# A change to a kernel

A Trainium2 kernel in raw Bass. Each change is traced through the code before it is run; then its result is given, and at the end why.

## The inputs

From the reference program:

~~~python
D_MODEL = 1024
BATCH = 1
SEQ = 256
DEPTH = 2
ATTN_HEADS = 8
ATTN_HEAD_DIM = 64
ATTN_V_DIM = 2 * ATTN_HEAD_DIM
ATTN_WIDTH = ATTN_HEADS * ATTN_V_DIM
Q_BLOCK = 128
NUM_BUCKETS = 32
MAX_DISTANCE = 128
SSM_INNER = 2 * D_MODEL
SSM_HEAD_DIM = 64
SSM_HEADS = SSM_INNER // SSM_HEAD_DIM
SSM_GROUPS = 4
SSM_STATE = 128
SSM_CONV = 5
SSM_CHUNK = 128
SSM_CONV_CH = SSM_INNER + 2 * SSM_GROUPS * SSM_STATE
MOE_GROUPS = 4
MOE_EXPERTS_PER_GROUP = 8
MOE_EXPERTS = MOE_GROUPS * MOE_EXPERTS_PER_GROUP
MOE_TOPK = 2
MOE_FF = 512
MOE_BLOCK = 128
Q_COLS = ATTN_HEADS * 2 * ATTN_HEAD_DIM
K_COLS = ATTN_HEADS * 2 * ATTN_HEAD_DIM
V_COLS = ATTN_WIDTH
Z_COLS = SSM_INNER
XBC_COLS = SSM_CONV_CH
DT_COLS = 2 * SSM_HEADS
GATE_COLS = D_MODEL
SPLITS = list(np.cumsum([Q_COLS, K_COLS, V_COLS, Z_COLS, XBC_COLS, DT_COLS, GATE_COLS]))
IN_COLS = Q_COLS + K_COLS + V_COLS + Z_COLS + XBC_COLS + DT_COLS + 2 * GATE_COLS
RMS_EPS = 1e-6
_drawn_inputs = setup_inputs
def setup_inputs(seed: int = 0) -> dict:
    key = jax.random.key(seed)
    ks = jax.random.split(key, 26)
    f32 = jnp.float32
    L = DEPTH
    def nrm(k, shape, scale):
        return jax.random.normal(k, shape, f32) * scale
    dt0 = jnp.exp(jax.random.uniform(ks[9], (L, 2, SSM_HEADS), f32, math.log(1e-3), math.log(1e-1)))
    return {
        "x": nrm(ks[0], (BATCH, SEQ, D_MODEL), 1.0),
        "norm1_g": 1.0 + nrm(ks[1], (L, D_MODEL), 0.02),
        "w_in": nrm(ks[2], (L, D_MODEL, IN_COLS), D_MODEL ** -0.5),
        "qk_norm_g": 1.0 + nrm(ks[3], (L, 2, ATTN_HEAD_DIM), 0.02),
        "lambda_qk": nrm(ks[4], (L, 4, ATTN_HEAD_DIM), 0.1),
        "attn_head_norm_g": 1.0 + nrm(ks[5], (L, ATTN_V_DIM), 0.02),
        "rel_bias": nrm(ks[6], (NUM_BUCKETS, ATTN_HEADS), 0.5),
        "conv_w": nrm(ks[7], (L, SSM_CONV, SSM_CONV_CH), SSM_CONV ** -0.5),
        "conv_b": nrm(ks[8], (L, SSM_CONV_CH), 0.02),
        "dt_bias": dt0 + jnp.log(-jnp.expm1(-dt0)),
        "a_log": jnp.log(jax.random.uniform(ks[10], (L, 2, SSM_HEADS), f32, 1.0, 16.0)),
        "d_skip": 1.0 + nrm(ks[11], (L, SSM_HEADS), 0.1),
        "ssm_norm_g": 1.0 + nrm(ks[12], (L, SSM_INNER), 0.02),
        "w_attn_out": nrm(ks[13], (L, ATTN_WIDTH, D_MODEL), ATTN_WIDTH ** -0.5),
        "w_ssm_out": nrm(ks[14], (L, SSM_INNER, D_MODEL), SSM_INNER ** -0.5),
        "w_out": nrm(ks[15], (L, D_MODEL, D_MODEL), D_MODEL ** -0.5),
        "norm2_g": 1.0 + nrm(ks[16], (L, D_MODEL), 0.02),
        "w_router_group": nrm(ks[17], (L, D_MODEL, MOE_GROUPS), D_MODEL ** -0.5),
        "b_router_group": nrm(ks[18], (L, MOE_GROUPS), 0.01),
        "w_router_expert": nrm(ks[19], (L, D_MODEL, MOE_EXPERTS), D_MODEL ** -0.5),
        "b_router_expert": nrm(ks[20], (L, MOE_EXPERTS), 0.01),
        "w_exp_gate": nrm(ks[21], (L, MOE_EXPERTS, D_MODEL, MOE_FF), D_MODEL ** -0.5),
        "w_exp_up": nrm(ks[22], (L, MOE_EXPERTS, D_MODEL, MOE_FF), D_MODEL ** -0.5),
        "w_exp_down": nrm(ks[23], (L, MOE_EXPERTS, MOE_FF, D_MODEL), MOE_FF ** -0.5),
    }
def setup_inputs(seed=0):
    import zlib
    import numpy as np
    out = dict(_drawn_inputs(seed))
    spreads = {}
    factors = {'b_router_group': 3.927}
    for name, (base, spread) in spreads.items():
        noise = np.random.default_rng([zlib.crc32(name.encode()), seed]).standard_normal(out[name].shape)
        drawn = base * np.exp(spread * noise) if base else spread * noise
        out[name] = jnp.asarray(drawn.astype(out[name].dtype))
    for name, factor in factors.items():
        out[name] = (out[name] * factor).astype(out[name].dtype)
    return out
~~~

## The kernel

This version passes the check below. Parts that the changes do not touch are left out, as marked.

~~~python
from contextlib import ExitStack
import numpy as np
import concourse.bass as bass
from concourse import mybir
F32 = mybir.dt.float32
F32R = mybir.dt.float32r
BF16 = mybir.dt.bfloat16
I32 = mybir.dt.int32
ALU = mybir.AluOpType
ACT = mybir.ActivationFunctionType
AX = mybir.AxisListType.X
P = 128
D = 1024
DEPTH = 2
TT = 2
KD = D // P
COLS = 512
HEADS, HD = 8, 64
SSM_HEADS, SSM_GROUPS, STATE = 32, 4, 128
# ... lines 20 to 22 left out
EXPERTS, GROUPS, PER_GROUP, FF = 32, 4, 8, 512
CAP = 64
PAIRS = PER_GROUP // 2
ALL_PAIRS = EXPERTS // 2
HALF = 4 * 64
QUARTERS = 4
HALVES = EXPERTS // 4
PASSES = TT * P // CAP
BUCKETS = 32
# ... lines 32 to 40 stand in the diff
FB = XB + 6
CHUNKS = 8
HIGHS = 4
SLOT = KD * COLS
# ... lines 45 to 48 left out
XT = INNER // P
# ... lines 50 to 52 left out
UNITS_SCAN = TT * SSM_GROUPS
# ... lines 54 to 66 left out
def bucket_onehot():
    width = 2 * TT * P
    oh = np.zeros((BUCKETS, width), np.float32)
    for j in range(width - 1):
        oh[int(bucket(np.array(TT * P - 1 - j))), j] = 1.0
    return oh
# ... lines 73 to 81 stand in the diff
        f += [(("p", b, t), (2 * b + t) % 4) for t in range(TT)]
        if 1 <= b <= 4:
# ... lines 84 to 111 left out
        for name, _, k in feed(i):
# ... lines 113 to 126 left out
        f += [(("wo", n, t), n + 2 * t) for t in range(TT)]
    f += [(("h2", k), 4 + k % 4) for k in range(KD)]
# ... lines 129 to 144 stand in the diff
    f += [("x", 4 * b + 3) for b in range(CT // 4)]
    f += [("v1", 0, 1), ("ga", 0, 1), ("gm", 0, 1), ("ga", 1, 1), ("gm", 1, 1)]
    f += [(name, n, 1) for name in ("ws", "wa") for n in range(2) for _ in range(2 if name == "ws" else 1)]
# ... lines 148 to 171 left out
    for key, bank in fills:
# ... lines 173 to 180 left out
class Phase:
    def __init__(self, layer, unit=None, group=None):
        self.layer, self.unit, self.group = layer, unit, group
        self.made = {}
    def plan(self, key):
        return (MIX_PLAN if self.unit is None else UNIT_PLAN)[key]
class Signal:
    def __init__(self, sem, mixer, unit, step=1, credit=0):
        self.sem, self.mixer, self.unit, self.step, self.credit = sem, mixer, unit, step, credit
    def at(self, ph, k):
        v = k * self.step + self.credit
        if ph.unit is not None:
            return self.sem, v + ph.unit * (self.unit * self.step)
        return self.sem, v + ph.layer * (self.mixer * self.step)
    def up(self, ph):
        ph.made[self] = ph.made.get(self, 0) + 1
        return self.sem, self.step
    def made(self, ph):
        return self.at(ph, ph.made[self])
def encoder(nc, x, columns, shared, w_router, w_dt, w_mix, rel_bias, w_exp_gate, w_exp_up, w_exp_down, out):
# ... lines 201 to 204 left out
    with ExitStack() as ctx:
        def sb(name, shape, dt=F32):
            return ctx.enter_context(nc.sbuf_tensor(name, shape, dt))
        def sig(name, mixer, unit, step=1, credit=0):
            return Signal(ctx.enter_context(nc.semaphore(name)), mixer, unit, step, credit)
# ... lines 210 to 216 stand in the diff
        top = [0]
        def region(words):
            at = top[0]
            top[0] += words
            return at
        def view(at, *shape, dt=F32):
            n = int(np.prod(shape))
            views[0] += 1
            v = nc.alloc_sbuf_tensor_at(f"view{views[0]}", [P, n], dt, offset=at_bytes + 4 * at)[:, :]
            if len(shape) == 2:
# ... lines 227 to 232 stand in the diff
        slot_at += [r_h, r_bt]
        X = view(region(2 * D), TT, D)
        r_xn = region(2 * D)
        r_q, r_k, r_v = region(2 * D), region(2 * D), region(2 * D)
        slot_at.append(r_q)
        slot8 = [view(a, KD, COLS) for a in slot_at]
        slot4 = [view(a, FF // P, D) for a in slot_at]
# ... lines 240 to 243 left out
        BCT = view(slot_at[5], BC, TT * P)
# ... lines 245 to 258 left out
        r_x = region(4 * D)
        Xtok = view(r_x, TT, INNER)
        ymTh, ymTl = (view(r, XT, TT * P, dt=F32R) for r in (r_x, slot_at[5]))
# ... lines 262 to 268 stand in the diff
        sq = view(r_w, 2 * D)
        acc = view(r_w, 3, TT * P)
# ... lines 271 to 274 left out
        ga0, gm0 = (view(r_g + i * 1024, TT, COLS) for i in range(2))
        sga, sgm = ([view(r + n * 1024, TT, COLS) for n in range(2)] for r in (r_v, r_w))
        junk = view(r_q, 2 * D)
# ... lines 278 to 296 stand in the diff
        pick = sb("pick", [3 * SSM_HEADS, SSM_HEADS], BF16)
        tri = sb("tri", [P, 2, P])
        tris = sb("tris", [P, P], BF16)
# ... lines 300 to 314 left out
        o_rb = o_d + SSM_HEADS
        o_lq = o_rb + GROUPS + EXPERTS
        bc_dt, bc_al, bc_d, bc_rb = (bc[:, a:b] for a, b in ((0, o_al), (o_al, o_d), (o_d, o_rb), (o_rb, o_lq)))
# ... lines 318 to 325 stand in the diff
        tmp = [Mt[:, i * 128:(i + 1) * 128].rearrange("p (a b) -> p a b", b=64) for i in range(8)]
        rt = view(r_rt, 8 * TT * EXPERTS).rearrange("p (a t e) -> p a t e", t=TT, e=EXPERTS)
        Xd = view(r_rt, COLS)
# ... lines 329 to 334 left out
        gw = sb("gw", [P, TT, EXPERTS])
        sb_logit = sb("logit", [P, TT, GROUPS + EXPERTS])
        flag = sb("flag", [P, 1], I32)
        gcol = sb("gcol", [P, 1])
# ... lines 339 to 342 left out
        loaded = [sig(f"loaded{s}", ring_loads[s] + sum(parts_of(n) for n in range(ORDER.index(s), 6 * ALL_PAIRS, SLOTS)), 0,
# ... lines 344 to 354 left out
        over_yeh = in_layers("over_yeh", 0, 2 * PAIRS)
# ... lines 356 to 369 left out
        soft = sig("soft", 5, 0)
        softa = sig("softa", 7, 0)
# ... lines 372 to 397 left out
        gw_ready = sig("gw_ready", 1, 0)
        yeh_ready = sig("yeh_ready", 2 * ALL_PAIRS, 0)
# ... lines 400 to 415 left out
        def fill(ph, *key):
            bank, n = ph.plan(key)
            sem_ = fills(ph)[bank].up(ph)
            assert ph.made[fills(ph)[bank]] == n, key
            return sem_
        def full(ph, *key):
            bank, n = ph.plan(key)
            return fills(ph)[bank].at(ph, n)
        def before(ph, *key):
            bank, n = ph.plan(key)
            return fills(ph)[bank].at(ph, n - 1)
        def free(ph, *key):
            bank, n = ph.plan(key)
            return drains(ph)[bank].at(ph, n - 1)
        def drain(ph, *key):
            bank, _ = ph.plan(key)
            return drains(ph)[bank].up(ph)
        def out_of(ph, *key):
            bank, n = ph.plan(key)
            return drains(ph)[bank].at(ph, n)
# ... lines 436 to 441 stand in the diff
        def all_passed(eng, of, ph):
            for b in range(8):
                eng.wait_ge(*of[b].at(ph, of[b].mixer if ph.unit is None else of[b].unit))
            eng.sem_inc(s_anchor, 1)
        def bank(ph, *key):
            return PS[:, ph.plan(key)[0], :]
# ... lines 448 to 458 left out
        def ds(i, n):
            return bass.ds(i, n) if not isinstance(i, int) else slice(i, i + n)
# ... lines 461 to 466 left out
        def _(sp):
# ... lines 468 to 473 left out
            def vectors(l, ph):
                def lr(a):
                    return a[ds(l, 1)]
                for dst, src in (
                    (bc[:, :], lr(shared).to_broadcast([P, SHARED])),
# ... lines 479 to 484 stand in the diff
                ph = Phase(l)
                def lr(a):
                    return a[ds(l, 1)]
                blocks = [w_mix[ds(l * BLOCKS + b, 1)].rearrange("a p f -> p (a f)") for b in range(BLOCKS)]
# ... lines 489 to 494 stand in the diff
                def load_part(n, part, parts, signal=None):
                    slot, width = ORDER[n % SLOTS], SLOT // parts
                    cols = slice(part * width, (part + 1) * width)
                    src = (w_exp_gate, w_exp_up, w_exp_down)[n % 6 // 2][ds(l * EXPERTS + 2 * (n // 6) + n % 2, 1)]
                    to = (slot4 if n % 6 // 2 == 2 else slot8)[slot]
                    sp.dma_start(to.rearrange("p k f -> p (k f)")[:, cols], src.rearrange("a p f -> p (a f)")[:, cols]
                                 ).then_inc(*(signal or loaded[slot]).up(ph))
                def used(n):
                    j, kind = n // 6, n % 6 // 2
                    return full(ph, *(("g", j), ("u", j), ("y2", j, 1))[kind])
                for i, src in enumerate(blocks):
# ... lines 506 to 508 left out
                    elif i - RING in (FB + 5, FB + 7):
                        sp.wait_ge(*chunk_used.at(ph, CHUNK_USE[(i - RING + 1) * CHUNKS - 1]))
                    else:
                        sp.wait_ge(*full(ph, *BLOCK_USE[i - RING]))
# ... lines 513 to 518 stand in the diff
                        sp.dma_start(BT, bass.AP(table_dram.tensor, 0, [[1, P], [WIN, HEADS], [1, 384]])
                                     ).then_inc(*bt_in.up(ph))
                    if i == FB + 5:
                        sp.wait_ge(*out_of(ph, "sc", ATT - 1))
                        sp.wait_ge(*full(ph, "y", UNITS_SCAN - 1))
# ... lines 524 to 537 left out
                load(0, 2, 1)
                load(1, 0, 0)
                sp.wait_ge(*full(ph, "wo", 0, 1))
# ... lines 541 to 546 stand in the diff
                        load_part(n, part, 4)
                for part in range(2):
# ... lines 549 to 551 left out
                for n in range(SLOTS + 4, 6 * ALL_PAIRS - 4):
                    sp.wait_ge(*used(n - SLOTS))
# ... lines 554 to 580 left out
            def up(ph, j, s):
                sp.dma_start(slot8[s].rearrange("p k f -> p (k f)"), w_exp_up[expert(ph, j, s)].rearrange("a p f -> p (a f)")
                             ).then_inc(*over_loaded[ph.layer][s].up(ph))
# ... lines 584 to 596 left out
            def unit(ph):
# ... lines 598 to 602 left out
            rows = out.rearrange("b (t p) d -> p (b t) d", p=P)
# ... lines 604 to 610 left out
        def _(pe):
# ... lines 612 to 656 left out
            def layer(l):
# ... lines 658 to 720 left out
                for c in range(CT + 3):
# ... lines 722 to 735 left out
                    if 0 <= e < XT + SSM_GROUPS:
                        src = us[:, e % 3, :] if e < XT else BCT[:, e - XT, :]
# ... lines 738 to 764 left out
                def scores(i):
# ... lines 766 to 769 left out
                    for m in range(2):
                        rows = slice(m * HD, (m + 1) * HD)
# ... lines 772 to 915 left out
                with pe.If(over > 0):
# ... lines 917 to 920 left out
                    all_passed(pe, over_drained[l], Phase(l, UNITS - 1))
            def scatter(ph, j, t):
                for n in range(2):
                    pe.wait_ge(*out_of(ph, "y2", j, n))
                    pe.wait_ge(*out_of(ph, "G", j))
                    pe.wait_ge(*free(ph, "s", j, t, n))
                    o, pick_t = bank(ph, "s", j, t, n), Gm[:, t * P:(t + 1) * P]
# ... lines 928 to 933 stand in the diff
                    if i == 0:
                        pe.wait_ge(*S_ready.at(ph, h + 1))
                    pe.wait_ge(*free(ph, *key))
                    for k in (2 * i, 2 * i + 1):
                        for t in range(TT):
                            for part in (XNh, XNl):
                                ins = pe.matmul(bank(ph, *key)[:, (k % 2) * HALF:(k % 2 + 1) * HALF],
                                                part[:, t, k * P:(k + 1) * P], S2[h % 2][:, t, :],
                                                start=(t == 0 and part is XNh), stop=(t == TT - 1 and part is XNl))
                    ins.then_inc(*fill(ph, *key))
# ... lines 944 to 952 left out
                for i in range(4):
                    pe.wait_ge(*free(ph, "xg", 0, i))
# ... lines 955 to 958 left out
                    first_gather(i, 0, XNl)
# ... lines 960 to 965 stand in the diff
                        last_up = kind == 1 and j == ALL_PAIRS - 1
                        if not last_up:
                            pe.wait_ge(*here(ph, j, kind, 0))
                            pe.wait_ge(*here(ph, j, kind, 1))
                        pe.wait_ge(*free(ph, name, j))
                        for k in range(KD):
                            if kind == 0 and j % 2 == 0 and k % 2 == 0:
                                pe.wait_ge(*out_of(ph, "xg", h, k // 2))
                            if last_up and k % 2 == 0:
# ... lines 975 to 1012 stand in the diff
                    if j < ALL_PAIRS - 1:
                        for e in range(2):
                            pe.wait_ge(*here(ph, j, 2, e))
                        for n in range(2):
# ... lines 1017 to 1022 stand in the diff
                        for k in range(FF // P):
                            pe.wait_ge(*tail_loaded[1][k].at(ph, 2))
                            for n in range(2):
                                down(n, k)
                    if j == ALL_PAIRS // 2:
# ... lines 1028 to 1035 stand in the diff
                for k in range(KD):
                    pe.wait_ge(*free(ph, "xg", k))
# ... lines 1038 to 1041 left out
                    ins.then_inc(*fill(ph, "xg", k))
                for k in range(KD - 2, KD):
                    pe.wait_ge(*out_of(ph, "xg", k))
# ... lines 1045 to 1090 left out
        def _(act):
            def scaled(ph, dst, key, col):
                act.wait_ge(*full(ph, *key))
                nc.scalar.activation(dst, bank(ph, *key)[:, 0:dst.shape[-1]], ACT.Copy,
                                     scale=vcols[ph.layer][:, col:col + 1]).then_inc(*drain(ph, *key))
            def cast(ph, first, count):
                for chunk in range(first, first + count):
                    b, c = divmod(chunk, CHUNKS)
                    if c == 0:
                        act.wait_ge(*loaded[b % RING].at(ph, b // RING + 1))
                    if chunk == REST + HIGHS:
                        act.wait_ge(*M_ready.at(ph, 2 * UNITS_SCAN))
                        act.wait_ge(*full(ph, "st", UNITS_SCAN - 1))
                    if chunk >= HIGHS:
                        act.wait_ge(*chunk_free(ph, chunk))
                    nc.scalar.activation(highs(chunk), weights(slot8, chunk), ACT.Copy).then_inc(*high_ready.up(ph))
# ... lines 1107 to 1109 left out
                                     **({} if scale is None else {"scale": scale})).then_inc(*tile_high.up(ph))
            def layer(l):
# ... lines 1112 to 1131 left out
                def qk_out(b):
                    dst = qT if b < 2 else kT
                    for t in range(TT):
                        act.wait_ge(*full(ph, "qkT", b, t))
                        nc.scalar.activation(dst[:, 4 * (b % 2):4 * (b % 2) + 4, t * P:(t + 1) * P],
                                             bank(ph, "qkT", b, t).rearrange("p (h t) -> p h t", h=4), ACT.Copy,
                                             scale=vcol[:, GQ + b // 2:GQ + b // 2 + 1]
                                             ).then_inc(*drain(ph, "qkT", b, t))
                for b in range(PB):
                    nxt = (b + 1) * CHUNKS
# ... lines 1142 to 1150 left out
                    for t in range(TT):
# ... lines 1152 to 1157 left out
                        elif b == 4:
                            nc.scalar.activation(V[:, t, 0:COLS], bank(ph, "p", b, t), ACT.Copy
                                                 ).then_inc(*drain(ph, "p", b, t))
                        else:
                            nc.scalar.activation(Z[:, t, (b - 5) * COLS:(b - 4) * COLS], bank(ph, "p", b, t),
                                                 ACT.Silu).then_inc(*drain(ph, "p", b, t))
                        if b < PB - 1 or t == 0:
                            cast(ph, nxt + 2 + t, 1)
                    if b == 4:
                        act.wait_ge(*soft.at(ph, 1))
# ... lines 1168 to 1187 stand in the diff
                        nc.scalar.activation(dend, dend, ACT.Exp).then_inc(*softa.up(ph))
                    if b == 7:
                        act.wait_ge(*full(ph, "cum"))
                        nc.scalar.activation(cumT.rearrange("p c d l -> p (c d l)"), PS[0:3 * SSM_HEADS, 6, :],
                                             ACT.Copy).then_inc(*drain(ph, "cum"))
# ... lines 1193 to 1305 left out
                for n in range(2):
                    for t in range(TT):
                        act.wait_ge(*out_of(ph, "wo", n, t))
                        nc.scalar.activation(sq[:, (2 * n + t) * COLS:(2 * n + t + 1) * COLS],
                                             X[:, t, n * COLS:(n + 1) * COLS], ACT.Square,
                                             accum_out=small[:, 2 * n + t:2 * n + t + 1]).then_inc(*sumsq.up(ph))
# ... lines 1312 to 1314 left out
                nc.scalar.activation(lgs, bank(ph, "lgT")[0:36, 0:TT * P], ACT.Copy).then_inc(*drain(ph, "lgT"))
                act.wait_ge(*r_ready.at(ph, 1))
                act.wait_ge(*sumsq.made(ph))
                for t in range(TT):
                    ins = nc.scalar.activation(XNh[:, t, :], X[:, t, :], ACT.Copy, scale=st[:, 64 + t:65 + t])
                ins.then_inc(*xnh_ready.up(ph))
# ... lines 1321 to 1327 stand in the diff
                for i in (0, 2):
                    gathered_out(0, i)
                act.wait_ge(*soft.at(ph, 4))
                nc.scalar.activation(rs4[:, 1], rs4[:, 0], ACT.Exp).then_inc(*rexp.up(ph))
                act.wait_ge(*soft.at(ph, 5))
                nc.scalar.activation(r1[:, 5, :], r1[:, 4, :], ACT.Exp).then_inc(*rexp.up(ph))
                check_made(ph, {"high_ready": high_ready, "tile_high": tile_high, "sumsq": sumsq, "u_ready": u_ready,
# ... lines 1335 to 1348 stand in the diff
                    with act.Fori(1, PASSES) as b:
                        with act.Fori(0, GROUPS) as g:
                            unit(Phase(l, (b - 1) * GROUPS + g, g))
                    all_passed(act, over_drained[l], Phase(l, UNITS - 1))
            def gate(ph, j):
# ... lines 1354 to 1382 stand in the diff
                for j in range(PAIRS):
                    gate(ph, j)
# ... lines 1385 to 1389 left out
        def _(dve):
# ... lines 1391 to 1413 left out
            def layer(l):
# ... lines 1415 to 1504 left out
                rest, rest2 = tmp[5], tmp[6]
# ... lines 1506 to 1578 left out
                        v.tensor_tensor(Lm, PS[:, 5, :], Lm, ALU.add).then_inc(*drain(ph, "D", j, q))
# ... lines 1580 to 1695 left out
                def select(h):
                    if h >= 2:
                        dve.wait_ge(*full(ph, "G", 2 * h - 3))
# ... lines 1699 to 1702 left out
                                              ALU.is_equal)
                    ins.then_inc(*S_ready.up(ph))
# ... lines 1705 to 1711 stand in the diff
                select(0)
                dve.wait_ge(*xnh_ready.at(ph, 1))
# ... lines 1714 to 1717 left out
                v.tensor_tensor(rs4[:, 0], gl, wide(gmax, GROUPS), ALU.subtract).then_inc(*soft.up(ph))
                v.tensor_tensor(dd, v2, v1, ALU.subtract).then_inc(*soft.up(ph))
                v.tensor_reduce(cmax[:, :], PS[:, 1, 64:96], AX, ALU.max).then_inc(*drain(ph, "rank"))
                dve.wait_ge(*out_of(ph, "rank"))
                v.tensor_scalar(flag[:, :], cmax[:, :], float(CAP), None, ALU.is_gt).then_inc(*flag_ready.up(ph))
                gathered_out(0, 1)
                gathered_out(0, 3)
# ... lines 1725 to 1749 stand in the diff
                                "mask": mask_ready, "flag": flag_ready, "S": S_ready, "gw": gw_ready})
                with dve.If(over > 0):
# ... lines 1752 to 1759 left out
                    all_passed(dve, over_drained[l], Phase(l, UNITS - 1))
            def gated(ph, j):
                dve.wait_ge(*full(ph, "u", j))
# ... lines 1763 to 1780 stand in the diff
            def unit(ph):
                dve.wait_ge(*before(ph, "xg", 0))
# ... lines 1783 to 1799 left out
                for k in range(1, KD, 2):
                    dve.wait_ge(*full(ph, "xg", k))
                    v.tensor_scalar(xgT[:, k, :], bank(ph, "xg", k), vcols[ph.layer][:, G2 + k:G2 + k + 1], None, ALU.mult
# ... lines 1803 to 1813 stand in the diff
        @block.gpsimd
        def _(pool):
# ... lines 1816 to 1914 left out
def blocked(w):
    n, rows, cols = w.shape
# ... lines 1917 to 1943 left out
def kernel(**inputs):
# ... lines 1945 to 1951 left out
    for name in _INS:
        a = _np.ascontiguousarray(inputs[name])
        arrays[f"in_{name}_dram"] = a
        args.append(nc.dram_tensor(f"in_{name}_dram", a.shape, _mybir.dt.from_np(a.dtype), kind="ExternalInput").ap())
    for i, (shape, dtype) in enumerate(_OUTS):
        dt = _mybir.dt.from_np(_np.dtype(dtype))
        args.append(nc.dram_tensor(f"out_{i}_dram", shape, dt, kind="ExternalOutput").ap())
# ... lines 1959 to 1961 left out
~~~

## The check

Each version is built for the chip and then run in the instruction-level simulator with its race detector on. The run must end, and the outputs must be finite and agree with the reference within bounds. A version can fail by a data race, a semaphore race, a deadlock, NaN or inf, wrong values, a read of memory that it has not written, or a refusal by the build. The simulator fills memory that was never written with NaN and refuses most reads of bytes that still belong to an earlier tile.

## Change 1, to the kernel above

~~~diff
--- before.py
+++ after.py
@@ -32,9 +32,10 @@
 EPS = 1e-6
 BIG = 1e30
 SHARED = 5 * SSM_HEADS + GROUPS + EXPERTS + 4 * HD
-SLOTS = 9
+SLOTS = 10
 RING = 3
-ORDER = (7, 3, 6, 4, 5, 8, 1, 2, 0)
+ORDER = (7, 3, 6, 4, 5, 8, 1, 2, 0, 9)
+PIECES = ((0, 2048), (2048, 1024), (3072, 1024))
 BLOCKS = 28
 PB = 9
 XB = PB
@@ -73,9 +74,11 @@
 def parts_of(n):
     if n >= 6 * ALL_PAIRS - 4:
         return 0
+    if n % SLOTS == SLOTS - 1:
+        return len(PIECES)
     return {SLOTS: 4, SLOTS + 1: 4, SLOTS + 2: 2, SLOTS + 3: 2}.get(n, 1)
 def gathered(j):
-    return (2 * (j % 2), 2 * (j % 2) + 1) if j // 2 + 1 < HALVES else ()
+    return j % 2 == 1 and j // 2 + 1 < HALVES
 def mixer_fills():
     f = [(("hT", k), 4 + k % 4) for k in range(KD)]
     for b in range(PB):
@@ -129,16 +132,32 @@
     f += [(("lgT",), 2), (("lg",), 0), (("rank",), 1)]
     f += [(("xg", 0, i), b) for i, b in enumerate((7, 2, 5, 6))]
     for j in range(ALL_PAIRS):
-        f += [(("g", j), 0), (("u", j), 1)]
+        f.append((("g", j), 0))
         if j:
-            f += [(("s", j - 1, 0, n), 5 + n) for n in range(2)]
-        f += [(("xg", j // 2 + 1, i), 4 if i % 2 else 7) for i in gathered(j)]
+            f += [(("s", j - 1, t, 0), 5 + t) for t in range(TT)]
+        if j == ALL_PAIRS - 1:
+            f.append((("G", j), 7))
+            f += [(("s", j - 1, t, 1), 5 + t) for t in range(TT)]
+            f.append((("u", j), 1))
+        else:
+            f.append((("u", j), 1))
+            if j:
+                f += [(("s", j - 1, t, 1), 5 + t) for t in range(TT)]
+        if gathered(j):
+            f.append((("xg", j // 2 + 1, 0), 0))
         f.append((("hh", j), 2))
-        if j:
-            f += [(("s", j - 1, 1, n), 5 + n) for n in range(2)]
-        f.append((("G", j), 7))
-        f += [(("y2", j, n), 3 + n) for n in range(2)]
-    f += [(("s", ALL_PAIRS - 1, t, n), 5 + n) for t in range(TT) for n in range(2)]
+        if j < ALL_PAIRS - 1:
+            f.append((("G", j), 7))
+        if gathered(j):
+            f.append((("xg", j // 2 + 1, 1), 1))
+        f.append((("y2", j, 0), 3))
+        if gathered(j):
+            f.append((("xg", j // 2 + 1, 2), 7))
+        f.append((("y2", j, 1), 4))
+        if gathered(j):
+            f.append((("xg", j // 2 + 1, 3), 2))
+    f += [(("s", ALL_PAIRS - 1, t, 0), 5 + t) for t in range(TT)]
+    f += [(("s", ALL_PAIRS - 1, t, 1), t) for t in range(TT)]
     return f
 def block_use():
     f = [("p", b, 1) for b in range(PB)]
@@ -210,7 +229,7 @@
         def once(name):
             return ctx.enter_context(nc.semaphore(name))
         PS = ctx.enter_context(nc.psum_tensor("PS", [P, 8, 512], F32))
-        WORDS = 6 * SLOT + 4 * D + 2 * D + 3 * 2 * D + 4 * D + HEADS * 384 + 4 * D + 1024 + UNITS_SCAN * P + 8 * TT * EXPERTS + 8 * P
+        WORDS = 6 * SLOT + 4 * D + 2 * D + 3 * 2 * D + 4 * D + HEADS * 384 + 4 * D + 1024 + UNITS_SCAN * P + 8 * TT * EXPERTS + 8 * P + (KD + 5 * TT) * 2 * SSM_HEADS
         at_bytes = (nc.sbuf_base + 31) // 32 * 32
         sb("arena", [P, WORDS])
         views = [0]
@@ -227,6 +246,8 @@
                 return v.rearrange("p (a b) -> p a b", b=shape[1])
             if len(shape) == 3:
                 return v.rearrange("p (a b c) -> p a b c", b=shape[1], c=shape[2])
+            if len(shape) == 4:
+                return v.rearrange("p (a b c d) -> p a b c d", b=shape[1], c=shape[2], d=shape[3])
             return v
         slot_at = [region(SLOT) for _ in range(6)]
         r_h, r_g, r_bt, r_m = region(2 * D), region(2 * D), region(HEADS * 384), region(1024)
@@ -262,7 +283,9 @@
         mgTh, mgTl = (view(r_x + i * 2 * D, KD, TT * P, dt=F32R) for i in range(2))
         rowT = view(r_xn, KD, TT * P)
         xgT = view(r_x, KD, PER_GROUP * CAP)
-        xgT2 = [view(r_x + i * 2 * D, KD, HALF) for i in range(2)]
+        xgT1 = view(r_x, KD, HALF)
+        yh, yl = (view(r_v + i * COLS, COLS, dt=F32R) for i in range(2))
+        yh_end, yl_end = (view(r_x + i * COLS, COLS, dt=F32R) for i in range(2))
         BT = view(r_bt, HEADS, 384)
         r_w = region(2 * D)
         XNh = view(r_w, TT, D, dt=F32R)
@@ -278,19 +301,22 @@
         r_cbt, r_rt = region(UNITS_SCAN * P), region(8 * TT * EXPERTS)
         cbt = view(r_cbt, UNITS_SCAN, P)
         high2 = view(r_cbt, HIGHS, COLS, dt=F32R)
-        Gm = view(r_cbt, TT * P, dt=F32R)
-        S2 = [view(r, TT, HALF, dt=F32R) for r in (r_cbt + TT * P, r_rt)]
+        pieces = (r_x + 2 * D, r_v + D, r_cbt)
         M = view(r_m, GH, P)
         r_lm = [region(4 * P) for _ in range(2)]
         Lms = [view(r, 4 * P) for r in r_lm]
         dtwh, dtwl = (view(r, KD, 2 * SSM_HEADS, dt=F32R) for r in r_lm)
         lgs = Lms[0][0:GROUPS + EXPERTS, 0:TT * P]
+        r_dtw, r_dtm = region(KD * 2 * SSM_HEADS), region(5 * TT * 2 * SSM_HEADS)
+        dtw = view(r_dtw, KD, 2 * SSM_HEADS)
+        dtm = view(r_dtm, 5, TT, 2 * SSM_HEADS)
+        Gm = view(r_dtw, TT * P, dt=F32R)
+        S2 = [view(r, TT, HALF, dt=F32R) for r in (r_dtm, r_rt)]
         assert top[0] == WORDS
         stb = sb("stb", [P, COLS])
         dts = stb[0:2 * SSM_HEADS, 0:TT * P]
         silug, hh = Lms
         hhT = stb.rearrange("p (k t) -> p k t", t=P)
-        dtw = sb("dtw", [P, KD, 2 * SSM_HEADS])
         wr = sb("wr", [P, KD, GROUPS + EXPERTS])
         ident = sb("ident", [P, P])
         identb = sb("identb", [P, P], BF16)
@@ -318,8 +344,9 @@
         bc_lq = bc[:, o_lq:].rearrange("p (a b) -> p a b", b=HD)
         st = sb("stat", [P, 96])
         small = sb("small", [P, 48])
-        dtm = sb("dtm", [P, 5, TT, 2 * SSM_HEADS])
         dtv, av, nac, eac, dend = (dtm[:, i] for i in range(5))
+        piece8 = [view(at, n // COLS, COLS) for at, (_, n) in zip(pieces, PIECES)]
+        piece4 = [view(at, n // D, D) for at, (_, n) in zip(pieces, PIECES)]
         ebias = av
         Mt = M[:, :, :].rearrange("p a b -> p (a b)")
         parts = Mt[:, 256:448].bitcast(BF16).rearrange("p (c d s h) -> p c d s h", c=TT, d=2, s=3)
@@ -436,6 +463,14 @@
         def expert_block(j, kind, e):
             n = 6 * j + 2 * kind + e
             return n, ORDER[n % SLOTS]
+        def rows8(slot, k):
+            if slot < len(slot8):
+                return slot8[slot][:, k, :]
+            return piece8[0][:, k, :] if k < 4 else piece8[k // 2 - 1][:, k % 2, :]
+        def rows4(slot, k):
+            if slot < len(slot4):
+                return slot4[slot][:, k, :]
+            return piece4[0][:, k, :] if k < 2 else piece4[k - 1][:, 0, :]
         def here(ph, j, kind, e):
             n, slot = expert_block(j, kind, e)
             return loaded[slot].at(ph, ring_loads[slot] + sum(parts_of(m) for m in range(n % SLOTS, n + 1, SLOTS)))
@@ -479,6 +514,9 @@
                     (wr[:, :, :].rearrange("p k c -> p (k c)"), lr(w_router).rearrange("a p c -> p (a c)")),
                 ):
                     sp.dma_start(dst, src).then_inc(*small_in.up(ph))
+            def step_weights(l, ph):
+                def lr(a):
+                    return a[ds(l, 1)]
                 sp.dma_start(dtw[:, :, :].rearrange("p k c -> p (k c)"), lr(w_dt).rearrange("a p c -> p (a c)")
                              ).then_inc(*dtw_in.up(ph))
             def layer(l, last):
@@ -489,6 +527,11 @@
                 def load(j, kind, e):
                     n, slot = expert_block(j, kind, e)
                     src = (w_exp_gate, w_exp_up, w_exp_down)[kind][ds(l * EXPERTS + 2 * j + e, 1)]
+                    if slot == SLOTS - 1:
+                        for to, (at, width) in zip(piece4 if kind == 2 else piece8, PIECES):
+                            sp.dma_start(to.rearrange("p k f -> p (k f)"), src.rearrange("a p f -> p (a f)")[:, at:at + width]
+                                         ).then_inc(*loaded[slot].up(ph))
+                        return
                     to = (slot4 if kind == 2 else slot8)[slot]
                     sp.dma_start(to.rearrange("p k f -> p (k f)"), src.rearrange("a p f -> p (a f)")
                                  ).then_inc(*loaded[slot].up(ph))
@@ -513,6 +556,10 @@
                     sp.dma_start(slot8[i % RING].rearrange("p k c -> p (k c)"), src).then_inc(*loaded[i % RING].up(ph))
                     if l == 0 and i == RING - 1:
                         vectors(0, ph)
+                        step_weights(0, ph)
+                    if l and i == RING - 1:
+                        sp.wait_ge(*full(Phase(l - 1), "s", ALL_PAIRS - 1, 1, 1))
+                        step_weights(l, ph)
                     if i == RING + 1:
                         sp.wait_ge(*filled[4].at(ph, 0))
                         sp.wait_ge(s_skew, 16)
@@ -541,6 +588,7 @@
                 load(1, 0, 1)
                 sp.wait_ge(*full(ph, "wo", 1, 1))
                 load(1, 1, 0)
+                load(1, 1, 1)
                 for part in range(4):
                     sp.wait_ge(*(quarter_used.at(ph, part + 1) if part < 3 else full(ph, "g", 0)))
                     for n in (SLOTS, SLOTS + 1):
@@ -928,6 +976,16 @@
                     pe.matmul(o, pick_t, yeh[:, n, :], start=True, stop=False)
                     pe.matmul(o, pick_t, yel[:, n, :], start=False, stop=True
                               ).then_inc(*fill(ph, "s", j, t, n))
+            def put_back(ph, j, n):
+                high_rows, low_rows = (yh_end, yl_end) if j == ALL_PAIRS - 1 and n else (yh, yl)
+                pe.wait_ge(*out_of(ph, "y2", j, n))
+                if n == 0:
+                    pe.wait_ge(*out_of(ph, "G", j))
+                for t in range(TT):
+                    pe.wait_ge(*free(ph, "s", j, t, n))
+                    o, pick_t = bank(ph, "s", j, t, n), Gm[:, t * P:(t + 1) * P]
+                    pe.matmul(o, pick_t, high_rows, start=True, stop=False)
+                    pe.matmul(o, pick_t, low_rows, start=False, stop=True).then_inc(*fill(ph, "s", j, t, n))
             def first_pass(ph):
                 def gather(h, i):
                     key = ("xg", h, i)
@@ -960,6 +1018,18 @@
                 pe.wait_ge(*xnl_ready.at(ph, 2))
                 for i in range(4):
                     first_gather(i, 1, XNl).then_inc(*fill(ph, "xg", 0, i))
+                def turned_selection(j):
+                    h, at = j // 2, (j % 2) * 2 * CAP
+                    if j == 0:
+                        pe.wait_ge(*gw_ready.at(ph, 1))
+                    pe.wait_ge(*free(ph, "G", j))
+                    for t in range(TT):
+                        pe.transpose(PS[:, 7, t * P:(t + 1) * P], S2[h % 2][:, t, at:at + P].bitcast(F32), ident[:, :])
+                    for t in range(TT):
+                        ins = pe.matmul(PS[:, 7, TT * P:TT * P + 2], S2[h % 2][:, t, at:at + P].bitcast(F32),
+                                        gw[:, t, 2 * j:2 * j + 2],
+                                        start=(t == 0), stop=(t == TT - 1))
+                    ins.then_inc(*fill(ph, "G", j))
                 for j in range(ALL_PAIRS):
                     h, at = j // 2, (j % 2) * 2 * CAP
                     for kind, name in enumerate(("g", "u")):
@@ -975,38 +1045,36 @@
                                 pe.wait_ge(*tail_loaded[0][k // 2].at(ph, 2))
                             for e in range(2):
                                 ins = pe.matmul(bank(ph, name, j)[e * CAP:(e + 1) * CAP, :],
-                                                xgT2[h % 2][:, k, at + e * CAP:at + (e + 1) * CAP],
-                                                slot8[expert_block(j, kind, e)[1]][:, k, :],
+                                                xgT1[:, k, at + e * CAP:at + (e + 1) * CAP],
+                                                rows8(expert_block(j, kind, e)[1], k),
                                                 start=(k == 0), stop=(k == KD - 1))
                             if j == 0 and k in ((1, 3, 5) if kind == 0 else (3,)):
                                 ins.then_inc(*quarter_used.up(ph))
                         ins.then_inc(*fill(ph, name, j))
-                    if j:
-                        scatter(ph, j - 1, 0)
-                    for i in gathered(j):
-                        gather(h + 1, i)
+                        if kind == 0:
+                            if j:
+                                put_back(ph, j - 1, 0)
+                            if j == ALL_PAIRS - 1:
+                                turned_selection(j)
+                                put_back(ph, j - 1, 1)
+                    if 0 < j < ALL_PAIRS - 1:
+                        put_back(ph, j - 1, 1)
+                    if gathered(j):
+                        gather(h + 1, 0)
                     pe.wait_ge(*out_of(ph, "u", j))
                     pe.wait_ge(*free(ph, "hh", j))
                     for k in range(FF // P):
                         ins = pe.transpose(PS[:, 2, k * P:(k + 1) * P], hh[:, k * P:(k + 1) * P], ident[:, :])
                     ins.then_inc(*fill(ph, "hh", j))
-                    if j == 0:
-                        pe.wait_ge(*gw_ready.at(ph, 1))
-                    pe.wait_ge(*free(ph, "G", j))
-                    for t in range(TT):
-                        pe.transpose(PS[:, 7, t * P:(t + 1) * P], S2[h % 2][:, t, at:at + P].bitcast(F32), ident[:, :])
-                    for t in range(TT):
-                        ins = pe.matmul(PS[:, 7, TT * P:TT * P + 2], S2[h % 2][:, t, at:at + P].bitcast(F32),
-                                        gw[:, t, 2 * j:2 * j + 2],
-                                        start=(t == 0), stop=(t == TT - 1))
-                    ins.then_inc(*fill(ph, "G", j))
-                    if j:
-                        scatter(ph, j - 1, 1)
+                    if j < ALL_PAIRS - 1:
+                        turned_selection(j)
+                    if gathered(j):
+                        gather(h + 1, 1)
                     pe.wait_ge(*out_of(ph, "hh", j))
                     def down(n, k):
                         for e in range(2):
                             ins = pe.matmul(PS[e * CAP:(e + 1) * CAP, 3 + n, :], hhT[:, k, e * CAP:(e + 1) * CAP],
-                                            slot4[expert_block(j, 2, e)[1]][:, k, n * COLS:(n + 1) * COLS],
+                                            rows4(expert_block(j, 2, e)[1], k)[:, n * COLS:(n + 1) * COLS],
                                             start=(k == 0), stop=(k == FF // P - 1))
                         if k == FF // P - 1:
                             ins.then_inc(*fill(ph, "y2", j, n))
@@ -1017,6 +1085,8 @@
                             pe.wait_ge(*free(ph, "y2", j, n))
                             for k in range(FF // P):
                                 down(n, k)
+                            if gathered(j):
+                                gather(h + 1, 2 + n)
                     else:
                         for n in range(2):
                             pe.wait_ge(*free(ph, "y2", j, n))
@@ -1028,8 +1098,8 @@
                         pe.wait_ge(*flag_ready.at(ph, 1))
                         pe.sem_inc(s_anchor, 1)
                         over = pe.value_load(flag[0:1, 0:1], min_val=0, max_val=1)
-                for t in range(TT):
-                    scatter(ph, ALL_PAIRS - 1, t)
+                for n in range(2):
+                    put_back(ph, ALL_PAIRS - 1, n)
                 return over
             def unit(ph):
                 pe.wait_ge(*over_S[ph.layer].at(ph, 1))
@@ -1168,20 +1238,20 @@
                         nc.scalar.activation(tmp[2], tmp[1], ACT.Exp, scale=-1.0).then_inc(*softa.up(ph))
                         act.wait_ge(*small_in.at(ph, 2))
                         nc.scalar.activation(bc_al, bc_al, ACT.Exp).then_inc(*softa.up(ph))
+                        nc.scalar.activation(small[:, 8:10], small[:, 6:8], ACT.Exp).then_inc(*softa.up(ph))
                         cast(ph, nxt + 4, 1)
                         act.wait_ge(*soft.at(ph, 2))
                         nc.scalar.activation(tmp[4], tmp[3], ACT.Ln).then_inc(*softa.up(ph))
-                        nc.scalar.activation(small[:, 8:10], small[:, 6:8], ACT.Exp).then_inc(*softa.up(ph))
-                        cast(ph, nxt + 5, 1)
-                        act.wait_ge(*soft.at(ph, 3))
-                        nc.scalar.activation(tmp[7], tmp[7], ACT.Ln).then_inc(*softa.up(ph))
-                        cast(ph, nxt + 6, 1)
+                        cast(ph, nxt + 5, 2)
                     elif b < PB - 1:
                         cast(ph, nxt + 4, 3)
                     if 1 <= b <= 4:
                         qk_out(b - 1)
                     if b < PB - 1:
                         cast(ph, nxt + 7, 1)
+                    if b == 4:
+                        act.wait_ge(*soft.at(ph, 3))
+                        nc.scalar.activation(tmp[7], tmp[7], ACT.Ln).then_inc(*softa.up(ph))
                     if b == 5:
                         act.wait_ge(*out_of(ph, "ac"))
                         nc.scalar.activation(eac, nac, ACT.Exp, scale=-1.0).then_inc(*softa.up(ph))
@@ -1321,7 +1391,7 @@
                 def gathered_out(h, i):
                     act.wait_ge(*full(ph, "xg", h, i))
                     for k in (2 * i, 2 * i + 1):
-                        ins = nc.scalar.activation(xgT2[h % 2][:, k, :],
+                        ins = nc.scalar.activation(xgT1[:, k, :],
                                                    bank(ph, "xg", h, i)[:, (k % 2) * HALF:(k % 2 + 1) * HALF],
                                                    ACT.Copy, scale=vcol[:, G2 + k:G2 + k + 1])
                     ins.then_inc(*drain(ph, "xg", h, i))
@@ -1335,14 +1405,23 @@
                                 "softa": softa, "p_ready": p_ready, "rexp": rexp, "L_ready": L_ready})
                 for j in range(ALL_PAIRS):
                     gate(ph, j)
-                    for i in gathered(j):
-                        if i % 2 == 0:
-                            gathered_out(j // 2 + 1, i)
-                    rest(ph, j)
+                    if j:
+                        high_rows(ph, j - 1, 1)
+                    if j == ALL_PAIRS - 1:
+                        selection_out(ph, j)
+                    hidden_out(ph, j)
+                    if j < ALL_PAIRS - 1:
+                        selection_out(ph, j)
+                    if gathered(j):
+                        gathered_out(j // 2 + 1, 0)
+                    high_rows(ph, j, 0)
+                    if gathered(j):
+                        gathered_out(j // 2 + 1, 2)
                     if j == 2:
                         act.wait_ge(*flag_ready.at(ph, 1))
                         act.sem_inc(s_anchor, 1)
                         over = act.value_load(flag[0:1, 0:1], min_val=0, max_val=1)
+                high_rows(ph, ALL_PAIRS - 1, 1)
                 check_made(ph, {"yeh": yeh_ready})
                 with act.If(over > 0):
                     all_passed(act, drained, ph)
@@ -1354,29 +1433,45 @@
                 act.wait_ge(*full(ph, "g", j))
                 act.wait_ge(*free(ph, "u", j))
                 nc.scalar.activation(silug, PS[:, 0, :], ACT.Silu).then_inc(*drain(ph, "g", j))
+            def hidden_out(ph, j):
+                act.wait_ge(*full(ph, "hh", j))
+                act.wait_ge(*before(ph, "y2", j, 1))
+                nc.scalar.activation(hhT.rearrange("p k t -> p (k t)"), PS[:, 2, :], ACT.Copy
+                                     ).then_inc(*drain(ph, "hh", j))
+            def selection_out(ph, j):
+                act.wait_ge(*full(ph, "G", j))
+                if j:
+                    act.wait_ge(*full(ph, "s", j - 1, 1, 1))
+                act.wait_ge(*free(ph, "y2", j, 1))
+                nc.scalar.activation(Gm, PS[:, 7, 0:TT * P], ACT.Copy)
+                for e in range(2):
+                    rows = slice(e * CAP, (e + 1) * CAP)
+                    ins = nc.scalar.activation(gcol[rows, :], PS[rows, 7, TT * P + e:TT * P + e + 1], ACT.Copy)
+                ins.then_inc(*drain(ph, "G", j))
+                act.wait_ge(*out_of(ph, "G", j))
+            def high_rows(ph, j, n):
+                act.wait_ge(*full(ph, "y2", j, n))
+                end = j == ALL_PAIRS - 1 and n
+                if n and not end:
+                    act.wait_ge(*full(ph, "s", j, 1, 0))
+                elif j and not end:
+                    act.wait_ge(*full(ph, "s", j - 1, 1, 1))
+                nc.scalar.activation(yh_end if end else yh, PS[:, 3 + n, :], ACT.Copy, scale=gcol[:, 0:1]
+                                     ).then_inc(*yeh_ready.up(ph))
             def rest(ph, j):
-                yeh_done = yeh_ready if ph.unit is None else over_yeh[ph.layer]
                 act.wait_ge(*full(ph, "hh", j))
                 act.wait_ge(*before(ph, "y2", j, 1))
                 nc.scalar.activation(hhT.rearrange("p k t -> p (k t)"), PS[:, 2, :], ACT.Copy
                                      ).then_inc(*drain(ph, "hh", j))
                 act.wait_ge(*full(ph, "G", j))
-                if ph.unit is None and j:
-                    act.wait_ge(*full(ph, "s", j - 1, 1, 1))
                 act.wait_ge(*free(ph, "y2", j, 1))
                 nc.scalar.activation(Gm, PS[:, 7, 0:TT * P], ACT.Copy)
-                if ph.unit is None:
-                    for e in range(2):
-                        rows = slice(e * CAP, (e + 1) * CAP)
-                        ins = nc.scalar.activation(gcol[rows, :], PS[rows, 7, TT * P + e:TT * P + e + 1], ACT.Copy)
-                else:
-                    ins = nc.scalar.activation(gcol[:, :], PS[:, 7, TT * P:TT * P + 1], ACT.Copy)
-                ins.then_inc(*drain(ph, "G", j))
+                nc.scalar.activation(gcol[:, :], PS[:, 7, TT * P:TT * P + 1], ACT.Copy).then_inc(*drain(ph, "G", j))
                 act.wait_ge(*out_of(ph, "G", j))
                 for n in range(2):
                     act.wait_ge(*full(ph, "y2", j, n))
                     nc.scalar.activation(yeh[:, n, :], PS[:, 3 + n, :], ACT.Copy, scale=gcol[:, 0:1]
-                                         ).then_inc(*yeh_done.up(ph))
+                                         ).then_inc(*over_yeh[ph.layer].up(ph))
             def unit(ph):
                 for k in range(0, KD, 2):
                     scaled(ph, xgT[:, k, :], ("xg", k), G2 + k)
@@ -1705,7 +1800,7 @@
                 def gathered_out(h, i):
                     dve.wait_ge(*full(ph, "xg", h, i))
                     for k in (2 * i, 2 * i + 1):
-                        ins = v.tensor_scalar(xgT2[h % 2][:, k, :],
+                        ins = v.tensor_scalar(xgT1[:, k, :],
                                               bank(ph, "xg", h, i)[:, (k % 2) * HALF:(k % 2 + 1) * HALF],
                                               vcol[:, G2 + k:G2 + k + 1], None, ALU.mult)
                     ins.then_inc(*drain(ph, "xg", h, i))
@@ -1725,25 +1820,30 @@
                 dve.wait_ge(*rexp.at(ph, 1))
                 gates()
                 for j in range(ALL_PAIRS):
+                    if j:
+                        low_rows(ph, j - 1, 1)
+                        add(ph, j - 1, 0)
                     if j % 2 == 0 and j // 2 + 1 < HALVES:
                         select(j // 2 + 1)
+                    if j == ALL_PAIRS - 1:
+                        add(ph, j - 1, 1)
                     gated(ph, j)
-                    if j:
-                        add(ph, j - 1, 0)
-                    for i in gathered(j):
-                        if i % 2:
-                            gathered_out(j // 2 + 1, i)
-                    if j:
+                    if 0 < j < ALL_PAIRS - 1:
                         add(ph, j - 1, 1)
-                    scaled_low(ph, j)
+                    if gathered(j):
+                        gathered_out(j // 2 + 1, 1)
+                    low_rows(ph, j, 0)
+                    if gathered(j):
+                        gathered_out(j // 2 + 1, 3)
                     if j == 2:
                         dve.wait_ge(*flag_ready.at(ph, 1))
                         dve.sem_inc(s_anchor, 1)
                         over = dve.value_load(flag[0:1, 0:1], min_val=0, max_val=1)
                     if j == ALL_PAIRS // 2 and l + 1 < DEPTH:
                         head_scales(Phase(l + 1))
-                for t in range(TT):
-                    add(ph, ALL_PAIRS - 1, t)
+                low_rows(ph, ALL_PAIRS - 1, 1)
+                for n in range(2):
+                    add(ph, ALL_PAIRS - 1, n)
                 check_made(ph, {"dve_step": dve_step, "rs_in": rs_in, "xn_ready": xn_ready, "soft": soft,
                                 "a_ready": a_ready, "decays": decays, "nmx": nmx_ready, "at": at_ready,
                                 "ya": ya_ready, "M": M_ready, "mg": mg_ready,
@@ -1763,18 +1863,24 @@
                 dve.wait_ge(*out_of(ph, "g", j))
                 dve.wait_ge(*before(ph, "hh", j))
                 v.tensor_tensor(hh, PS[:, 1, :], silug, ALU.mult).then_inc(*drain(ph, "u", j))
-            def add(ph, j, t):
-                for n in range(2):
+            def add(ph, j, n):
+                for t in range(TT):
                     x_ = X[:, t, n * COLS:(n + 1) * COLS]
                     dve.wait_ge(*full(ph, "s", j, t, n))
                     v.tensor_tensor(x_, bank(ph, "s", j, t, n), x_, ALU.add
                                     ).then_inc(*drain(ph, "s", j, t, n))
+            def low_rows(ph, j, n):
+                end = j == ALL_PAIRS - 1 and n
+                dve.wait_ge(*out_of(ph, "G", j))
+                dve.wait_ge(*yeh_ready.at(ph, 2 * j + n + 1))
+                v.scalar_tensor_tensor(out=yl_end if end else yl, in0=PS[:, 3 + n, :], scalar=gcol[:, 0:1],
+                                       in1=yh_end if end else yh, op0=ALU.mult, op1=ALU.subtract
+                                       ).then_inc(*drain(ph, "y2", j, n))
             def scaled_low(ph, j):
-                yeh_done = yeh_ready if ph.unit is None else over_yeh[ph.layer]
                 dve.wait_ge(*out_of(ph, "G", j))
                 for n in range(2):
                     dve.wait_ge(*full(ph, "y2", j, n))
-                    dve.wait_ge(*yeh_done.at(ph, 2 * j + n + 1))
+                    dve.wait_ge(*over_yeh[ph.layer].at(ph, 2 * j + n + 1))
                     v.scalar_tensor_tensor(out=yel[:, n, :], in0=PS[:, 3 + n, :], scalar=gcol[:, 0:1],
                                            in1=yeh[:, n, :], op0=ALU.mult, op1=ALU.subtract
                                            ).then_inc(*drain(ph, "y2", j, n))
@@ -1803,11 +1909,11 @@
                                     ).then_inc(*drain(ph, "xg", k))
                 for j in range(PAIRS):
                     gated(ph, j)
-                    for t in range(TT if j else 0):
-                        add(ph, j - 1, t)
+                    for n in range(2 if j else 0):
+                        add(ph, j - 1, n)
                     scaled_low(ph, j)
-                for t in range(TT):
-                    add(ph, PAIRS - 1, t)
+                for n in range(2):
+                    add(ph, PAIRS - 1, n)
                 check_made(ph, {"dve_step": over_step[ph.layer], "S": over_S[ph.layer], "Sg": over_Sg[ph.layer]})
             for l in range(DEPTH):
                 layer(l)
~~~

### Trace

1. The hunks, in order.
- Constants: `SLOTS` 9→10, slot 9 ends `ORDER`, `PIECES`.
- `parts_of`: 3 for slot 9; `gathered` true for odd j below 14.
- `mixer_fills`: new order; "s" in bank 5+t (last pair, n=1: bank t); "xg" in banks 0, 1, 7, 2.
- `WORDS` grows by `dtw` and `dtm`; `view` takes four dims.
- `xgT2` becomes one `xgT1` at `r_x`; `yh`, `yl` at `r_v`; `yh_end`, `yl_end` at `r_x`.
- `pieces` at `r_x+2D`, `r_v+D`, `r_cbt`; `Gm` on `r_dtw`; `S2[0]` on `r_dtm`.
- `rows8`, `rows4`.
- SP: `step_weights`, three-part `load`, extra `load(1, 1, 1)`.
- PE: `put_back`, `turned_selection`, reordered loop.
- ACT: two softa activations move; `xgT1`; `hidden_out`, `selection_out`, `high_rows`.
- DVE: `xgT1`, `low_rows`, `add` by n, also in `unit`.

2. Sizes. The arena gains 128·64/... in words: (8+10)·64 = 1152, the same words that `sb("dtw")` (512) and `sb("dtm")` (640) give up, so the total is unchanged. `Gm` needs 256 of 512 words. `S2[0]` needs 2·256 = 512 of 640. Pieces: `r_x+2048` for 2048 words ends at `r_x+4D`; `r_v+1024` for 1024 lies above `yh`, `yl` (0..1023); `r_cbt` is 8·128 = 1024. All fit. `rows8(9,5)` is `piece8[1][:,1]`, words 2560..3071 of the block, which is row 5. `rows4(9,3)` is `piece4[2][:,0]`, words 3072..4095. Both map correctly.

3. Plan against PE order. For odd j<14 PE issues g, s(·,0), u, s(·,1), xg0, hh, G, xg1, y2(0), xg2, y2(1), xg3, the order of the list. For j=15: g, s(14,·,0), G, s(14,·,1), u, hh, y2, also as listed. The `fill` assertion holds.

4. Single `xgT1`. Can gathered rows for h+1 overwrite rows that u(j) still reads? The writers wait for `full("xg", h+1, i)`, and those matmuls follow u(j), the last reader of half h, in PE order. The Trainium skill, "TensorE: Matmul & The Clock Gate", states that matmuls complete in program order. g(j+1) waits `out_of("xg", h, k//2)` before reading. Closed both ways.

5. `yh`, `yl` shared by n. ACT `high_rows(j,1)` waits `full("s", j,1,0)`, the last reader of the n=0 contents; `high_rows(j,0)` waits `full("s", j-1,1,1)`. `low_rows` follows `yeh_ready` at 2j+n+1, so `yl` inherits those waits. Does ACT overwrite `yh` while DVE reads it as `in1`? s(j,·,0) waited `out_of("y2", j,0)`, the completion of that read. `yeh_ready` rises in order (0,0), (0,1), … to 32, matching the index. `yh_end` at `r_x` is written after `full("y2",15,1)`, after u(15) read `xgT1`.

6. `Gm`, `gcol`. `selection_out(j)` waits `full("s", j-1,1,1)` (last `Gm` reader) and `free("y2", j,1)`, the drain of y2(j-1,1), which followed `high_rows(j-1,1)`; both `gcol` readers are done. At j=15 PE transposes G(15) into bank 7 and then runs `put_back(14,1)`, still on the old `Gm`; ACT copies only afterwards. Correct.

7. Deadlock at j=1. PE: g(1), then `put_back(0,0)` needs `low_rows(0,0)`, issued in DVE trip 0. u(1) follows, then `put_back(0,1)` needs `low_rows(0,1)`, which needs `high_rows(0,1)`. ACT runs `gate(1)` first (g(1) full, u(0) drained), then `high_rows(0,1)` with s(0,1,0) full. DVE: `low_rows(0,1)`, `add(0,0)` frees banks 5, 6, `gated(1)`, `add(0,1)`. xg0 needs bank 0 drained by `gate(1)`; xg1 needs bank 1 drained by `gated(1)`; xg2 needs `selection_out(1)`; xg3 needs `hidden_out(1)`. ACT's `gathered_out(1,0)` follows only hh and G. g(2) needs bank 0 from it, u(2) bank 1 from DVE `gathered_out(1,1)`, G(2) bank 7 from ACT `gathered_out(1,2)`. No cycle.

8. `gate` waits `free("u", j)`. For j=2 the previous bank-1 drain is now xg(1,1), which DVE issues after `gated(1)` read `silug`. That drain increments on a later DVE instruction than `gated(1)`, but the fill of xg(1,1) waited for the drain of u(1), so the order is transitive. `gated(2)` waits `before("hh",2)`, now the fill of xg(1,3), after hh(1) in PE order. At j=15, DVE runs `add(14,0)`, `add(14,1)`, `gated(15)`; ACT runs `selection_out(15)` after s(14,1,1), which precedes u(15). Live.

9. `select(h)` waits `full("G", 2h-3)`: for h=2, G(1), the last reader of `S2[0]`; the gather of h=0 is earlier still. `select(h+1)` comes at even j, its gather at j+1. Sound.

10. Next layer. `dtw` now shares `Gm`; `step_weights(l)` waits for `full(prev, "s",15,1,1)`, the last first-pass reader. The overflow block also uses `Gm`; whether it runs, and the wait that holds SP at the layer start, stand in lines left out. `dtm` over `S2[0]` is written after the last read of `S2[0]`, for G(13), through the layer's own chain.

11. Slot-9 loads. `load(1,1,1)` (n=9) follows `full("wo",1,1)`. It writes `r_x+2D`, which holds `mgTl`, read by the "wo" matmuls, so that wait covers it. `r_v+D` holds `sga[1]`, consumed before `full("wo",1,1)`. `r_cbt` holds `high2`, which PE reads for weight chunks up to "wo". `lgT`, `rowT` use `r_xn`, `Lms`. Later n=19, 29, … go through the loop with `used(n-10)`: n=19 waits for u(1). `parts_of` gives 3, in both `here` and the mixer count; the body of that loop and `ring_loads[9]` are left out. The three DMAs share `loaded[9]`, but `here` waits for the full count.

12. Quarter loads. n=10, 11 are now the down blocks of j=1, into slots 7, 3, the gate blocks of j=0. Part p overwrites 1024 words, rows 2p, 2p+1, after `quarter_used` p+1; part 3 after g(0). n=12, 13 replace n=2, 3, the u(0) blocks. The replaced blocks remain n-SLOTS. Is n=9 loaded twice or n=13 missed? `SLOTS+2`, `SLOTS+3` and `range(SLOTS+4, …)` shift together; the first lines are left out. Tail blocks 92..95 replace 82..85: up(13) and down... in numbers, 80, 81 are up(13), 82, 83 down(13), 84, 85 gate(14). With nine slots they replaced 83..86, where 86 is up(14). The new predecessors are no later than the old, so waits written either way cover them. None is slot 9.

13. softa order. Old: 1 exp tmp[2], 2 `bc_al`, 3 ln tmp[4], 4 exp `small[8:10]`, 5 ln tmp[7]. New: 3 is `small[8:10]`, 4 is ln tmp[4]. Two questions arise. First, `small[:, 6:8]` was read after `soft.at(ph, 2)` and is now read after `soft.at(ph, 1)` only. Second, a DVE wait for softa 3 before reading tmp[4] would now pass on the `small` activation. The diff has no DVE hunk in that region, so its waits are those of the passing code. The DVE lines are left out. If DVE consumed tmp[4] at softa 3 to produce soft 3, its read is unordered against the Ln. If it waits for 4, both are covered. tmp[7] with a separate Ln after soft 3 suggests a refinement step computed from tmp[4]; in the old order ACT's 3 was the Ln on tmp[4] itself and its 4 came after it, so either count was valid for tmp[4].

14. Weighing. The expert loop, buffers, counts and plan close on printed lines. The riskiest new access in them is the shared `yh` write, closed by `act.wait_ge(*full(ph, "s", j, 1, 0))`. The open place is step 13: printed lines show a read losing its `soft` 2 wait and two counts swapping with no consumer edit, but the deciding lines are absent and no failure follows from what is printed. The forecast is a pass, with a data race there as the main alternative.

Verdict before the run: it passes the check (chance of passing: 52 in 100).

### Result

The version passed the check. It also gave the right result on a Trainium2 chip.

## Why change 1 passed

A near version read memory that it had not written, or went out of bounds:

~~~text
RuntimeError: Attempt to read data for sbuf tensor view82_130 (id: 108) accessed memory that's potentially conflicting with
  - view88_136 (line 244, 
~~~

From that version to this one:

~~~diff
--- before.py
+++ after.py
@@ -348,5 +348,4 @@
         piece8 = [view(at, n // COLS, COLS) for at, (_, n) in zip(pieces, PIECES)]
         piece4 = [view(at, n // D, D) for at, (_, n) in zip(pieces, PIECES)]
-        piece_rows = [view(at, n) for at, (_, n) in zip(pieces, PIECES)]
         ebias = av
         Mt = M[:, :, :].rearrange("p a b -> p (a b)")
@@ -530,6 +529,6 @@
                     src = (w_exp_gate, w_exp_up, w_exp_down)[kind][ds(l * EXPERTS + 2 * j + e, 1)]
                     if slot == SLOTS - 1:
-                        for to, (at, width) in zip(piece_rows, PIECES):
-                            sp.dma_start(to, src.rearrange("a p f -> p (a f)")[:, at:at + width]
+                        for to, (at, width) in zip(piece4 if kind == 2 else piece8, PIECES):
+                            sp.dma_start(to.rearrange("p k f -> p (k f)"), src.rearrange("a p f -> p (a f)")[:, at:at + width]
                                          ).then_inc(*loaded[slot].up(ph))
                         return
~~~

The tenth slot is three scattered `pieces`, and each has two names over the same bytes: `piece8` and `piece4`. PE reads gate and up blocks through `rows8` (`piece8`) and down blocks through `rows4` (`piece4`).

The deciding rule comes from the check and the message, not from a skill page: the simulator refuses most reads of bytes that still belong to another tensor. The line that satisfies it is `zip(piece4 if kind == 2 else piece8, PIECES)`, which makes each DMA write under the name its reader uses, as `to = (slot4 if kind == 2 else slot8)[slot]` does for whole slots.

The near version wrote the same addresses through a third set of views, `piece_rows`. The message gives view numbers only. `view82_130` and `view88_136` lie six apart; three `piece8` and three `piece4` views are created before `piece_rows`, so they are likely `piece8[0]` and `piece_rows[0]`. That fits the first slot-9 block: n = 9 is `load(1, 1, 1)`, an up block, whose row k = 0 is read from `piece8[0]`.

The bytes and waits are the same in both versions, so that refusal concerns names only; no chip run of the near version is shown.

The trace in hindsight. Steps 3 to 9 and 12 carried the forecast, and their banks and block numbers recount. The gap: step 2 mapped the reads and step 11 ordered the slot-9 loads, but neither checked that writer and reader use the same view, the place where the near version broke; step 14 named `yh` as riskiest.

Steps 10 to 13 rested on left-out lines; step 11's readers of `high2` and `sga[1]` and step 13's "refinement step" were guesses. The result settles step 13 as far as the runs go: the race detector found nothing in the swapped `softa` counts or the earlier read of `small[:, 6:8]`. Whether the overflow block ran is not shown.

To carry over. When a change lays several `alloc_sbuf_tensor_at` tensors over the same SBUF bytes, check for each kind of load that the DMA writes through the very tensor that the reader later uses. Matching offsets and correct waits do not satisfy the simulator's ownership check.
